# A change to a kernel

A Trainium2 kernel in Tile. Each change is traced through the code before it is run; then its result is given, and at the end why.

## The inputs

From the reference program:

~~~python
D_MODEL = 1024
BATCH = 1
SEQ = 1024
DEPTH = 2
DEC_BATCH = 8
DEC_SEQ = 8
PAST_LEN = 8192
PAGE_SIZE = 128
N_MIXERS = 2
N_A = (DEPTH + N_MIXERS - 1) // N_MIXERS
N_B = DEPTH // N_MIXERS
N_META = 16
EPS = 1e-6
GDN_HEADS = 8
GDN_DK = 128
GDN_DV = 128
GDN_KEY = GDN_HEADS * GDN_DK
GDN_VAL = GDN_HEADS * GDN_DV
GDN_CONV_CH = 2 * GDN_KEY + GDN_VAL
GDN_PROJ = GDN_CONV_CH + GDN_VAL + 2 * GDN_HEADS
GDN_CONV_W = 4
GDN_CHUNK = 64
POOL_WINDOWS = (2, 4, 8, 16)
POOL_GROUPS = 4
POOL_GW = D_MODEL // POOL_GROUPS
POOL_BUF = max(POOL_WINDOWS) - 1
D_FF = 2816
FFN_CONV_W = 3
kernel_name = 'gdn_pool_convffn_hybrid_step'
_drawn_inputs = setup_inputs
def setup_inputs(seed: int = 0) -> dict:
    key = jax.random.key(seed)
    ks = jax.random.split(key, 22)
    def nrm(k, shape, s):
        return jax.random.normal(k, shape, jnp.float32) * s
    dt = jnp.exp(jax.random.uniform(ks[12], (N_A, GDN_HEADS), jnp.float32,
                                    minval=math.log(1e-3), maxval=math.log(1e-1)))
    return {
        'x_prompt': nrm(ks[0], (BATCH, SEQ, D_MODEL), 1.0),
        'x_sample': nrm(ks[1], (DEC_BATCH, DEC_SEQ, D_MODEL), 1.0),
        'state_gdn_conv': nrm(ks[2], (N_A, DEC_BATCH, GDN_CONV_W - 1, GDN_CONV_CH), 1.0),
        'state_gdn_rec': nrm(ks[3], (N_A, DEC_BATCH, GDN_HEADS, GDN_DK, GDN_DV), GDN_DK ** -0.5),
        'state_pool': nrm(ks[4], (N_B, DEC_BATCH, POOL_BUF, D_MODEL), 1.0),
        'state_ffn_conv': nrm(ks[5], (DEPTH, DEC_BATCH, FFN_CONV_W - 1, 2 * D_FF), 1.0),
        'meta_tokens': nrm(ks[6], (N_META, D_MODEL), 1.0),
        'norm_mix': 1.0 + nrm(ks[7], (DEPTH, D_MODEL), 0.02),
        'norm_ffn': 1.0 + nrm(ks[8], (DEPTH, D_MODEL), 0.02),
        'gdn_w_in': nrm(ks[9], (N_A, D_MODEL, GDN_PROJ), D_MODEL ** -0.5),
        'gdn_conv_w': nrm(ks[10], (N_A, GDN_CONV_W, GDN_CONV_CH), GDN_CONV_W ** -0.5),
        'gdn_A_log': jnp.log(jax.random.uniform(ks[11], (N_A, GDN_HEADS), jnp.float32, minval=1.0, maxval=16.0)),
        'gdn_dt_bias': dt + jnp.log(-jnp.expm1(-dt)),
        'gdn_norm_w': 1.0 + nrm(ks[13], (N_A, GDN_DV), 0.02),
        'gdn_w_out': nrm(ks[14], (N_A, GDN_VAL, D_MODEL), GDN_VAL ** -0.5),
        'pool_w': nrm(ks[15], (N_B, POOL_GROUPS, POOL_GW, POOL_GW), POOL_GW ** -0.5),
        'pool_scale': 1.0 + nrm(ks[16], (N_B, D_MODEL), 0.05),
        'ffn_w_up': nrm(ks[17], (DEPTH, D_MODEL, 2 * D_FF), D_MODEL ** -0.5),
        'ffn_conv_w': nrm(ks[18], (DEPTH, FFN_CONV_W, 2 * D_FF), FFN_CONV_W ** -0.5),
        'ffn_conv_b': nrm(ks[19], (DEPTH, 2 * D_FF), 0.01),
        'ffn_w_down': nrm(ks[20], (DEPTH, D_FF, D_MODEL), D_FF ** -0.5),
        'norm_final': 1.0 + nrm(ks[21], (D_MODEL,), 0.02),
    }
def setup_inputs(seed=0):
    import zlib
    import numpy as np
    out = dict(_drawn_inputs(seed))
    spreads = {}
    factors = {'gdn_norm_w': 12.524,
     'ffn_conv_b': 6.699,
     'norm_final': 20.646,
     'norm_ffn': 2.773,
     'pool_scale': 11.184}
    for name, (base, spread) in spreads.items():
        noise = np.random.default_rng([zlib.crc32(name.encode()), seed]).standard_normal(out[name].shape)
        drawn = base * np.exp(spread * noise) if base else spread * noise
        out[name] = __import__('jax').numpy.asarray(drawn.astype(out[name].dtype))
    for name, factor in factors.items():
        out[name] = (out[name] * factor).astype(out[name].dtype)
    return out
~~~

## The kernel

This version passes the check below. Parts that the changes do not touch are left out, as marked.

~~~python
import heapq
import itertools
from contextlib import ExitStack
import numpy as np
import concourse.bass as bass
import concourse.tile as tile
from concourse import mybir
F32 = mybir.dt.float32
F32R = mybir.dt.float32r
AF = mybir.ActivationFunctionType
ALU = mybir.AluOpType
PSUM = bass.MemoryType.PSUM
DRAM = bass.MemoryType.DRAM
P = 128
D = 1024
KT = 8
N_META = 16
SEQ = 1024
NPR = N_META + SEQ
NSEQ = 8
LS = 8
NSA = NSEQ * LS
NT = NPR + NSA
CH = 368
NCH = 3
PC2 = NPR - 2 * CH
NTP = 1152
NU = 9
H = 8
FF = 2816
NPAIR = 22
NUP = 44
EPS = 1e-6
NEG = -1e30
GROUPS = ((0, 3), (3, 3), (6, 3))
NEWTON = ((0, 3), (3, 3), (6, 2))
GW = 384
PROWS = 10
TAIL0 = 1024
INV = 2.6
NTAIL = N_META + NSA
C_NM0, C_NF0, C_NM1, C_NF1, C_NFIN, C_PSC = 0, 8, 16, 24, 32, 40
C_GCW = 48
C_GNW = 144
C_FCW = 145
C_FCB = C_FCW + 2 * NUP * 3
C_ALOG = C_FCB + 2 * NUP
C_DTB = C_ALOG + 1
NCV = C_DTB + 1
K_ONE, K_PR = 0, 128
NCK = 128 + 64
K_ID, K_MF, K_MT, K_RB = 0, 128, 256, 384
NCM = 384 + 9
class Slots:
    def __init__(self):
        self.t = 0
        self.n = 0
        self.q = []
    def tick(self):
        self.t += 1
        while self.q and self.q[0][0] <= self.t:
            heapq.heappop(self.q)[2]()
    def drain(self):
        while self.q:
            self.t = max(self.t, self.q[0][0])
            heapq.heappop(self.q)[2]()
    def spawn(self, gen, prev=None):
        job = Job(gen, prev)
        def step(at):
            if not job.done:
                d = job.step()
                if d is not None:
                    self.n += 1
                    heapq.heappush(self.q, (at + d, self.n, lambda: step(at + d)))
        step(self.t)
        return job
class Job:
    def __init__(self, gen, prev=None):
        self.gen, self.done, self.prev = gen, False, prev
    def step(self):
        if self.prev and not self.prev.done:
            return 1
        d = next(self.gen, None)
        self.done = d is None
        return d
    def finish(self):
        if self.prev:
            self.prev.finish()
        while not self.done:
            self.step()
class Stream:
    def __init__(self, nc, slots, seq, pool, tag, bufs, stages, delay=8):
        self.nc, self.slots, self.seq = nc, slots, seq
        self.pool, self.tag, self.bufs, self.stages, self.delay = pool, tag, bufs, stages, delay
        self.st, self.parts, self.spare = {}, {}, []
        self.nf = self.ns = self.low = 0
    def need(self, i):
        while self.ns <= i:
            if self.nf == self.ns:
                self._fetch()
            self._prep()
    def prep(self, most=2):
        while most and self.ns < min(self.nf, self.low + self.bufs) \
                and self.slots.t - self.st[self.ns][1] >= self.delay:
            self._prep()
            most -= 1
    def free(self, low):
        self.low = low
        for i in [i for i in self.parts if i < low]:
            del self.parts[i]
        self.fetch()
    def fetch(self, n=0):
        while self.nf < min(self.ns + (n or self.stages), len(self.seq)):
            self._fetch()
    def _prep(self):
        st = self.st.pop(self.ns)[0]
        hi = self.pool.tile([P, 512], F32R, tag=self.tag + "h", name="whi", bufs=self.bufs)
        lo = self.pool.tile([P, 512], F32R, tag=self.tag + "l", name="wlo", bufs=self.bufs)
        self.nc.scalar.copy(hi, st)
        self.nc.gpsimd.tensor_tensor(lo, st, hi.bitcast(F32), op=ALU.subtract)
        self.parts[self.ns] = (hi, lo)
        self.ns += 1
    def _fetch(self):
        st = self.spare.pop() if self.spare else \
            self.pool.tile([P, 512], F32, tag=self.tag + "s", name="wst", bufs=self.stages)
        self.nc.sync.dma_start(out=st, in_=self.seq[self.nf])
        self.st[self.nf] = (st, self.slots.t)
        self.nf += 1
# ... lines 129 to 131 left out
    def deficit(f, x):
        return f[1] * min(1.0, (x - f[2]) / (f[3] - f[2])) - f[4]
# ... lines 134 to 153 left out
def build(nc, tc, I, O, stop=None):
    es = ExitStack()
    V, A, G, T, SY = nc.vector, nc.scalar, nc.gpsimd, nc.tensor, nc.sync
    slots = Slots()
    def pool(name, bufs=1, ctx=es, space=None, side=None):
        kw = {"reuse_waits": "tile", "side": side}
        if space == DRAM:
            kw = {"space": space}
        elif space == PSUM:
            kw = {"space": space, "reuse_waits": "tile"}
        return ctx.enter_context(tc.tile_pool(name=name, bufs=bufs, **kw))
    per = pool("per")
    dr = pool("dr", space=DRAM)
    cv = per.tile([P, NCV], F32, name="cv")
    ck = per.tile([P, NCK], F32, name="ck")
    epsc = per.tile([P, 1], F32, name="epsc")
    V.memset(epsc, EPS)
    onec = per.tile([P, 1], F32, name="onec")
# ... lines 172 to 174 left out
    cm = mixp.tile([P, NCM], F32, name="cm")
    ident = cm[:, K_ID:K_ID + P]
    ones = ck[:, K_ONE:K_ONE + P]
    hhi = hlo = None
    def new_h(ctx):
        nonlocal hhi, hlo
        hp = pool("hp", 1, ctx)
        hhi = hp.tile([P, KT, NT], F32R, name="hhi")
        hlo = hp.tile([P, KT, NT], F32R, name="hlo")
    def col(c):
        return cv[:, c:c + 1]
    def ck_(c):
        return slice(c * CH, (c + 1) * CH)
    def v3(a, t=P):
        return a.rearrange("p (u t) -> p u t", t=t)
    def flat(a):
        return a.rearrange("p u t -> p (u t)")
    table = [None]
    def lnexp():
        if table[0] != "ln":
            A.preload_act_table_set("natural_log_exp_and_others")
        table[0] = "ln"
    def silu(out, in_, f=AF.Silu):
        table[0] = None
        A.activation(out, in_, f)
    def mm3(ps, hi, lo, kts, rhi, rlo, start=True, stop=True, tick=2):
        n = len(kts)
        for j, (w, k) in enumerate(kts):
            ws = slice(w * P, (w + 1) * P)
            T.matmul(ps, hi[:, ws], rhi(k), start=start and j == 0, stop=False)
            T.matmul(ps, hi[:, ws], rlo(k), start=False, stop=False)
            T.matmul(ps, lo[:, ws], rhi(k), start=False, stop=stop and j == n - 1)
            if tick and (j + 1) % tick == 0:
                slots.tick()
    def hview(c):
        return (lambda k: hhi[:, k, ck_(c)]), (lambda k: hlo[:, k, ck_(c)])
    KALL = [(k, k) for k in range(KT)]
    def rstd_steps(xc, tp, psp, tag, out, pace=1):
        acc = tp.tile([P, 2, CH], F32, tag="nac", name="nac")
        sqs = []
        for i in range(4):
            sq = tp.tile([P, 2, CH], F32, tag="nsq", name="nsq")
# ... lines 217 to 221 left out
        yield pace
        V.tensor_tensor(acc[:, 0, :], acc[:, 0, :], acc[:, 1, :], op=ALU.add)
        yield 2 * pace
        ss = psp.tile([P, 512], F32, tag=tag, name="ss")
        T.matmul(ss[:, :CH], ones, acc[:, 0, :], start=True, stop=True)
        yield 1
        r = tp.tile([P, CH], F32, tag="nr", name="nr")
        lnexp()
        A.activation(r, ss[:, :CH], AF.Ln, bias=epsc, scale=1.0 / D)
        A.activation(r, r, AF.Exp, scale=-0.5)
        out.append(r)
        yield pace
    def norm_steps(xc, wcol, c, tp, psp, tag, pace=1, pace2=1):
        out = []
        yield from rstd_steps(xc, tp, psp, tag, out, pace)
        yield from scale_steps(xc, wcol, c, tp, out[0], pace=pace2)
    def scale_steps(xc, wcol, c, tp, r, even=V, odd=G, pace=1):
        s = ck_(c)
        late = None
        for k in range(KT):
            hf = tp.tile([P, CH], F32, tag="nhf", name="nhf")
            V.scalar_tensor_tensor(hf, xc[:, k, :], col(wcol + k), r, op0=ALU.mult, op1=ALU.mult)
            if late:
                late()
            A.copy(hhi[:, k, s], hf)
            def late(k=k, hf=hf):
                (odd if k % 2 else even).tensor_tensor(hlo[:, k, s], hf, hhi[:, k, s].bitcast(F32),
                                                       op=ALU.subtract)
# ... lines 250 to 252 left out
    kd_d = [dr.tile([P, NTP], F32, name=f"kd{h}") for h in range(H)]
    qd_d = [dr.tile([P, NTP], F32, name=f"qd{h}") for h in range(H)]
    vd_d = [dr.tile([P, NTP], F32, name=f"vd{h}") for h in range(H)]
    zd_d = [dr.tile([P, NTP], F32, name=f"zd{h}") for h in range(H)]
    Qd_d = dr.tile([H, P, NTP], F32, name="Qd")
    xb_d = dr.tile([P, 4096], F32, name="xb")
    xt_d = dr.tile([P, 4096], F32, name="xt")
    x8_d = dr.tile([H, P, P], F32, name="x8")
    grow_d = dr.tile([H, NTP], F32, name="grow")
    brow_d = dr.tile([H, NTP], F32, name="brow")
    cols = mixp.tile([P, NU, 3, H], F32, name="cols")
# ... lines 264 to 266 left out
    ab = pool("ab", 1, ea)
    pg = pool("apg", 4, ea, PSUM)
    px = pool("apx", 4, ea, PSUM)
    AHEAD = 4
# ... lines 271 to 278 left out
    cst = ab.tile([P, 24, NSEQ, 3], F32, name="cst")
    tailp = ab.tile([P, 24, 3], F32, name="tailp")
    tails = ab.tile([P, 24, NSEQ, 3], F32, name="tails")
    def conv_chunk(t, c, ps, dst):
        n = CH if c < 2 else PC2
        b = c * CH
        w = [col(C_GCW + 4 * t + j) for j in range(4)]
        rp = ab.tile([P, 3 + CH + 3 * NSEQ], F32, tag="raw", name="raw", bufs=3)
        V.tensor_copy(rp[:, 0:3], tailp[:, t, :]) if c else V.memset(rp[:, 0:3], 0.0)
        A.copy(rp[:, 3:3 + n], ps[:, :n])
        acc = ab.tile([P, CH], F32, tag="acc", name="acc", bufs=3)
        A.activation(acc, ps[:, :CH], AF.Copy, scale=w[3])
        if c == 2:
            rs = v3(rp[:, 3 + n:], 3 + LS)
# ... lines 293 to 295 left out
        for d in (1, 2, 3):
            V.scalar_tensor_tensor(acc[:, :n], rp[:, 3 - d:3 - d + n], w[3 - d], acc[:, :n],
                                   op0=ALU.mult, op1=ALU.add)
        if c == 2:
            as_ = v3(acc[:, n:CH], LS)
            for d in (1, 2, 3):
                V.scalar_tensor_tensor(as_, rs[:, :, 3 - d:3 - d + LS], w[3 - d], as_,
                                       op0=ALU.mult, op1=ALU.add)
            G.tensor_copy(tails[:, t, :, :], rs[:, :, LS:LS + 3])
        silus.append(lambda: silu(dst[:, b:b + CH], acc))
    silus = []
    def flush(n):
        while len(silus) > n:
            silus.pop(0)()
    busy = []
    def l2norm(dst, kind):
        while busy:
            yield 1
        busy.append(dst)
        sq = ab.tile([P, NT], F32, tag="sq", name="sq")
        rr = ab.tile([P, NT], F32, tag="rr", name="rr")
        A.activation(sq, dst[:, :NT], AF.Square)
        yield 10
        lnexp()
        for c in range(NCH):
            ss = px.tile([P, 512], F32, tag="px", name="ss")
            T.matmul(ss[:, :CH], ones, sq[:, ck_(c)], start=True, stop=True)
            A.activation(rr[:, ck_(c)], ss[:, :CH], AF.Ln, bias=epsc)
        A.activation(rr, rr, AF.Exp, scale=-0.5)
        if kind == "q":
            V.scalar_tensor_tensor(dst[:, :NT], dst[:, :NT], float(P) ** -0.5, rr, op0=ALU.mult, op1=ALU.mult)
# ... lines 327 to 330 left out
    def rows_steps(lg):
        a_ = slice(32, 40)
        R = kp.tile([P, NTP], F32, tag="Q", name="R", bufs=2)
        sm = kp.tile([P, NTP], F32, tag="E", name="sm", bufs=2)
        g = kp.tile([P, NTP], F32, tag="E", name="g", bufs=2)
        t1 = kp.tile([P, NTP], F32, tag="Gb", name="t1")[:, :NT]
        t2 = kp.tile([P, NTP], F32, tag="Bb", name="t2")[:, :NT]
        nA = ab.tile([P, 1], F32, name="nA")
        SY.dma_start(out=sm, in_=I["scanm"])
        G.memset(R, 0.0)
        G.memset(g[a_], 0.0)
        silu(R[0:8, :NT], lg[0:8, :NT], AF.Sigmoid)
        A.activation(t1[a_], lg[a_, :NT], AF.Abs, bias=cv[a_, C_DTB:C_DTB + 1])
        A.activation(t2[a_], lg[a_, :NT], AF.Relu, bias=cv[a_, C_DTB:C_DTB + 1])
        lnexp()
        A.activation(nA[a_], cv[a_, C_ALOG:C_ALOG + 1], AF.Exp)
        A.activation(t1[a_], t1[a_], AF.Exp, scale=-1.0)
        A.activation(t1[a_], t1[a_], AF.Ln, bias=onec[a_])
        yield 2
        V.tensor_scalar(nA[a_], nA[a_], -1.0, None, op0=ALU.mult)
        V.tensor_tensor(t1[a_], t1[a_], t2[a_], op=ALU.add)
        V.tensor_scalar(g[a_, :NT], t1[a_], nA[a_], None, op0=ALU.mult)
        V.tensor_tensor_scan(R[a_], sm[a_], g[a_], 0.0, op0=ALU.mult, op1=ALU.add)
        SY.dma_start(out=brow_d, in_=R[0:8])
        SY.dma_start(out=grow_d, in_=R[a_])
# ... lines 356 to 365 left out
        for g0, gn in GROUPS:
            ps = px.tile([P, 3, P], F32, tag="px", name="pt")
# ... lines 368 to 370 left out
            V.tensor_copy(cols[:, g0:g0 + gn, :, :], pv[:, :, :, 0:8])
        A.activation(cols[:, :, 2, :], cols[:, :, 2, :], AF.Exp)
        yield 1
    def k_steps(h, kT):
        while busy or not rows[0].done or h > 1 and not kj[h - 2].done:
            yield 1
        Gb = kp.tile([P, NTP], F32, tag="Gb", name="Gb")
        Bb = kp.tile([P, NTP], F32, tag="Bb", name="Bb")
        SY.dma_start(out=Gb, in_=grow_d[h:h + 1, :].partition_broadcast(P))
        SY.dma_start(out=Bb, in_=brow_d[h:h + 1, :].partition_broadcast(P))
        E = kp.tile([P, NTP], F32, tag="E", name="E", bufs=2)
        for u in range(NU):
            s = slice(u * P, (u + 1) * P)
            m = cm[:, K_MF:K_MF + P] if u < 8 else cm[:, K_MT:K_MT + P]
            V.scalar_tensor_tensor(E[:, s], Gb[:, s], cols[:, u, 1, h:h + 1], m,
                                   op0=ALU.subtract, op1=ALU.add)
        yield from l2norm(kT, "k")
        A.activation(E, E, AF.Exp)
        G.tensor_tensor(E, E, Bb, op=ALU.mult)
        Q = kp.tile([P, NU, P], F32, tag="Q", name="Q", bufs=2)
        yield 11
        SY.dma_start(out=kd_d[h], in_=kT)
        for g0, gn in GROUPS:
            ps = px.tile([P, 3, P], F32, tag="px", name="kk")
# ... lines 395 to 403 left out
        SY.dma_start(out=Qd_d[h], in_=flat(Q))
    def q_steps(h, qT):
        yield from l2norm(qT, "q")
        yield 8
        SY.dma_start(out=qd_d[h], in_=qT)
    def spill(dd, t):
        yield 2
        SY.dma_start(out=dd, in_=t)
# ... lines 412 to 429 left out
    def inverses(sp):
        Qb = sp.tile([P, 64, 64], F32, name="Qb")
        Qt = sp.tile([P, 16, 16], F32, name="Qt")
# ... lines 433 to 440 left out
        Xa = sp.tile([P, PROWS, 64], F32, name="Xa")
        Xb = sp.tile([P, 64 - PROWS, 64], F32, name="Xb")
        ta = sp.tile([P, PROWS * (64 - PROWS)], F32, name="ta")
        tb = sp.tile([P, 1024], F32, name="tb")
        Xt = sp.tile([P, 16, 16], F32, name="Xt")
        G.memset(tb, 0.0)
        SY.dma_start(out=x8_d.rearrange("h p t -> p h t"), in_=v3(tb))
# ... lines 448 to 453 left out
        XT = Qb.rearrange("p b a -> p a b")
        SY.dma_start(out=xb_d[:, 0:64 * PROWS], in_=flat(Xa))
        SY.dma_start(out=xb_d[:, 64 * PROWS:], in_=flat(Xb))
# ... lines 457 to 461 left out
        SY.dma_start(out=xt_d, in_=flat(Qb))
# ... lines 463 to 466 left out
    def a_begin(i):
        kind, h = order[i]
        if kind == "k":
            if h >= 3:
                kj[h - 3].finish()
        elif len(oj) >= 3:
            oj[-3].finish()
        outs[i] = ab.tile([P, NTP], F32, tag="ko" if kind == "k" else "oo", name="out", bufs=3)
        if kind != "ba":
            G.memset(outs[i][:, NT:], 0.0)
    def a_half(x, ps, c):
        i, m = half[x]
        wa.need(x)
        rh, rl = hview(c)
        hi, lo = wa.parts[x]
        mm3(ps[:, :CH], hi, lo, [(k, 4 * m + k) for k in range(4)], rh, rl, start=m == 0, stop=m == 1)
        if c == NCH - 1:
            wa.free(x + 1)
        wa.prep()
        wa.fetch()
    def a_out(i, c, ps):
        kind, h = order[i]
        if kind == "ba":
            A.copy(outs[i][0:40, ck_(c)], ps[0:40, :CH])
        elif kind == "z":
            silu(outs[i][:, ck_(c)], ps[:, :CH])
        else:
            conv_chunk(tid[i], c, ps, outs[i])
            flush(1)
            return
        flush(0)
    def a_chunk(i, c):
        ps = pg.tile([P, 512], F32, tag="pg", name="ps")
        for m in range(2):
            a_half(2 * i + m, ps, c)
        a_out(i, c, ps)
    def a_first(c):
        pss = [pg.tile([P, 512], F32, tag="pg", name="ps") for i in range(AHEAD)]
        for m in range(2):
            for i in range(AHEAD):
                a_half(AHEAD * m + i, pss[i], c)
                if m:
                    a_out(i, c, pss[i])
                    if c == NCH - 1 and i == 0:
                        a_done(0)
    def a_done(i):
        kind, h = order[i]
        dst = outs.pop(i)
        if kind == "ba":
            rows.append(slots.spawn(rows_steps(dst)))
            oj.append(rows[0])
        elif kind == "k":
            kj.append(slots.spawn(k_steps(h, dst)))
        elif kind == "q":
            oj.append(slots.spawn(q_steps(h, dst)))
        else:
            oj.append(slots.spawn(spill((vd_d if kind == "v" else zd_d)[h], dst)))
    with ExitStack() as en:
        np_ = pool("np", 2, en)
        class TP:
            def tile(self, shape, dt, tag, name):
                return np_.tile(shape, dt, tag=tag, name=name, bufs={"nhf": 4, "nsq": 3, "nac": 1, "nr": 2}[tag])
        tp = TP()
        xcs = []
        def xload(c, n):
            xcs.append(np_.tile([P, KT, CH], F32, tag="xc", name="xc"))
            for k in range(0, KT, n):
                SY.dma_start(out=xcs[c][:, k:k + n, :], in_=I["xT"][c][:, k:k + n, :])
        lnexp()
        SY.dma_start(out=ck, in_=I["ctab"])
        xload(0, 2)
        SY.dma_start(out=cv, in_=I["cvec"])
        for nm in ("sq", "rr"):
            t = ab.tile([P, NT], F32, tag=nm, name=nm)
# ... lines 541 to 544 left out
        SY.dma_start(out=cm, in_=I["cmat"])
        SY.dma_start(out=cst, in_=I["gcs"])
        rs = [[] for c in range(NCH)]
        def rstd(c, pace=1):
            return rstd_steps(xcs[c], tp, px, "px", rs[c], pace)
        def scale(c, pace=1):
            yield from scale_steps(xcs[c], C_NM0, c, tp, rs[c][0], odd=G if c else V, pace=pace)
        first, second = Job(rstd(0)), Job(rstd(1))
# ... lines 553 to 557 left out
        wa.need(1)
        job = Job(scale(0))
        for x in range(2, 2 * AHEAD):
            job.step()
            if x % 2 and x < 7:
                second.step()
            wa.need(x)
        job.finish()
        for i in range(AHEAD):
            a_begin(i)
        xload(2, 4)
        def upto(job, n, then):
            while not job.done:
                yield n
                job.step()
            yield from then
        job = slots.spawn(upto(second, 1.6, scale(1, 0.25)))
        a_first(0)
        job.finish()
        job = slots.spawn(itertools.chain(rstd(2, 1.4), scale(2, 0.25)))
        a_first(1)
        job.finish()
    ek = ExitStack()
    kp = pool("kp", 1, ek)
# ... lines 582 to 589 left out
    def load(h):
        t = heads.setdefault(h, {})
        for nm in "GBkqv":
            t[nm] = cl.tile([P, NTP], F32, tag="l" + nm, name="l" + nm)
        SY.dma_start(out=t["G"], in_=grow_d[h:h + 1, :].partition_broadcast(P))
        SY.dma_start(out=t["B"], in_=brow_d[h:h + 1, :].partition_broadcast(P))
        for nm, src in (("q", qd_d), ("k", kd_d), ("v", vd_d)):
            SY.dma_start(out=t[nm], in_=src[h])
    def load2(h):
        t = heads.setdefault(h, {})
        t["Q"] = cl.tile([P, 8, P], F32, tag="lQ", name="lQ", bufs=2)
        t["T8"] = cl.tile([P, 1, P], F32, tag="l8", name="l8", bufs=2)
        SY.dma_start(out=flat(t["Q"]), in_=Qd_d[h][:, 0:TAIL0])
        for a in range(2):
            b = slice(64 * a, 64 * a + 64)
            for d, src in ((Tbd, xt_d), (Xbd, xb_d)):
                SY.dma_start(out=d[b, :, b],
                             in_=src[64 * a + 8 * h:64 * a + 8 * h + 8, :].rearrange("u (j t) -> j u t", t=64))
        SY.dma_start(out=t["T8"][:, 0, :], in_=x8_d[h])
    pend = []
    def flush_pend():
        while pend:
            pend.pop(0)()
    def pause(cost):
        yield cost
        flush_pend()
    def newton(h, psp, tag):
        Q = heads[h]["Q"]
        def mm(g0, gn, lh, rh):
            ps = psp.tile([P, 3, P], F32, tag=tag, name="nw")
            for u in range(gn):
                T.matmul(ps[:, u, :], lh[:, u, :], rh[:, u, :], start=True, stop=True)
            return ps[:, :gn, :]
        ms = []
        for g0, gn in NEWTON:
            m = cl.tile([P, 3, P], F32, tag="nm", name="nm", bufs=3)[:, :gn, :]
            ps = mm(g0, gn, Q[:, g0:g0 + gn, :], Tbd[:, g0:g0 + gn, :])
            pend.append(lambda m=m, ps=ps: A.copy(m, ps))
            ms.append(m)
            yield from pause(0.22 * gn)
        for (g0, gn), m in zip(NEWTON, ms):
            g = slice(g0, g0 + gn)
            p2 = mm(g0, gn, m, Xbd[:, g, :])
            pend.append(lambda g=g, p2=p2: V.scalar_tensor_tensor(Q[:, g, :], Xbd[:, g, :], 2.0, p2,
                                                                  op0=ALU.mult, op1=ALU.subtract))
            yield from pause(0.22 * gn)
    def after_inverses():
# ... lines 637 to 640 left out
        Xbd = cl.tile([P, 8, P], F32, name="Xbd")
        Tbd = cl.tile([P, 8, P], F32, name="Tbd")
# ... lines 643 to 649 left out
    def background(budget):
        nonlocal bg
        credit[0] += budget
        while bg and credit[0] > 0:
            c = next(bg, None)
            if c is None:
                bg = ()
                slots.spawn(after_inverses())
            else:
                credit[0] -= c
    bg = sub = None
    credit = [0.0]
    for i in range(AHEAD, len(order)):
        a_begin(i)
        for c in range(NCH):
            a_chunk(i, c)
            if c == 0 and i > AHEAD:
# ... lines 667 to 677 left out
    SY.dma_start(out=O["gconv_p"], in_=tailp)
    SY.dma_start(out=O["gconv_s"], in_=tails)
# ... lines 680 to 686 left out
    xT = xp.tile([P, KT, NT], F32, name="xT")
    cw = pool("cw", 1)
    NG = 6
    ENDS = ((2, 6), (6, 2))
    units, items = [], []
    wdl = [(None, 2 * p + j, m) for p in range(H // 2) for m in range(2) for j in range(2)]
    for l, (m0, m1) in enumerate(ENDS):
        for p0, p1 in ((0, m0), (m0, NPAIR - m1), (NPAIR - m1, NPAIR)):
            prs = range(p0, p1)
            if p0 == m0:
                for i in prs:
                    units += [(l, i, hf, c) for hf in range(2) for c in range(NCH)]
                    w = [[len(wdl)], [len(wdl) + 1]]
                    wdl += [(l, i, 0), (l, i, 1)]
                    items += [(l, (i,), c, w) for c in range(NCH)]
                continue
            for c in range(NCH):
                units += [(l, i, hf, c) for i in prs for hf in range(2)]
                for i in prs[::2]:
                    w = []
                    for m in range(2):
                        w.append([len(wdl), len(wdl) + 1])
                        wdl += [(l, i, m), (l, i + 1, m)]
                    items.append((l, (i, i + 1), c, w))
    wul, utile = [], []
    for l, i, hf, c in units:
        if not wul or wul[-1] != (l, i, hf):
            wul.append((l, i, hf))
        utile.append(len(wul) - 1)
    wd = Stream(nc, slots, [(I["w_out"][i] if l is None else I["w_dn"][l, i])[:, 512 * m:512 * m + 512]
                            for l, i, m in wdl], cw, "d", 4, 2)
    def gtile(nm):
        return cw.tile([P, GW], F32R, tag=nm, name=nm, bufs=NG)
# ... lines 720 to 726 left out
    kbm = c1.tile([P, NTP + 80], F32, name="kbm")
    qdm = c1.tile([P, NTP + 80], F32, name="qdm")
    Sall = c1.tile([P, NU, P], F32, name="Sall")
    kdm = c1.tile([P, NU, P], F32, name="kdm")
    G.memset(kbm, 0.0)
    G.memset(qdm, 0.0)
    S2 = [c1.tile([P, P], F32, name=f"S{i}") for i in range(2)]
    passed = [0] * H
    oready = {}
    def prep(h):
        t = heads[h]
        Gb, Bb = t["G"], t["B"]
        eGl = c2.tile([P, 17], F32, tag="eGl", name="eGl")
        A.activation(eGl[:, 0:8], Gb[:, 127:1024:128], AF.Exp)
        A.activation(eGl[:, 8:17], Gb[:, NPR - 1:NT:LS], AF.Exp)
        t["eGl"] = eGl
        for nm in ("kb", "qdd", "kd", "bv", "AT"):
            t[nm] = {}
        for gi, (g0, gn) in enumerate(GROUPS):
# ... lines 746 to 748 left out
            def tl(nm):
                return c2.tile([P, gn, P], F32, tag=nm, name=nm, bufs=5)
            E = c1.tile([P, 3, P], F32, tag="E", name="E", bufs=2)
            eG = c1.tile([P, 3, P], F32, tag="eG", name="eG", bufs=2)
            A.activation(eG, v3(Gb[:, s]), AF.Exp)
            for u in range(gn):
                m = cm[:, K_MF:K_MF + P] if g0 + u < 8 else cm[:, K_MT:K_MT + P]
                V.scalar_tensor_tensor(E[:, u, :], Gb[:, (g0 + u) * P:(g0 + u + 1) * P],
                                       cols[:, g0 + u, 1, h:h + 1], m, op0=ALU.subtract, op1=ALU.add)
            yield from pause(0.15)
            A.activation(E, E, AF.Exp)
            qd = tl("qd")
            G.tensor_tensor(qd, v3(t["q"][:, s]), eG, op=ALU.mult)
# ... lines 762 to 764 left out
            ps = pq.tile([P, 3, P], F32, tag="pq", name="qk")
# ... lines 766 to 768 left out
            AT = tl("AT")
            pend.append(lambda: V.tensor_tensor(AT, ps, E, op=ALU.mult))
            yield from pause(0.22 * gn)
            for nm, src, ci in (("kd", "k", 2), ("bv", "v", 0)):
                pt = pq.tile([P, 3, P], F32, tag="pq", name="tr")
# ... lines 774 to 777 left out
                def evac():
                    for u in range(gn):
                        A.activation(d[:, u, :], pt[:, u, :], AF.Copy, scale=cols[:, g0 + u, ci, h:h + 1])
                pend.append(evac)
                yield from pause(0.11 * gn)
            t["kb"][g0], t["qdd"][g0], t["AT"][g0] = kb, qd, AT
    def zload(h):
        heads[h]["z"] = zs = c1.tile([P, NTP], F32, tag="lz", name="lz", bufs=2)
        SY.dma_start(out=zs, in_=zd_d[h])
    def chain(h):
# ... lines 788 to 790 left out
        SY.dma_start(out=Sall[:, 1:, :], in_=I["srec"][h])
        later = Slots()
        S = None
        def gated(gi, op):
# ... lines 795 to 798 left out
            sq = c2.tile([P, GW], F32, tag="osq", name="osq")
            osb = c2.tile([P, GW], F32, tag="osb", name="osb")
            A.activation(sq, of, AF.Square)
            yield 1
            V.scalar_tensor_tensor(osb, of, col(C_GNW), zs[:, s], op0=ALU.mult, op1=ALU.mult)
            yield 1
            ss = pq.tile([P, 512], F32, tag="pq", name="ss")
            T.matmul(ss[:, :GW], ones, sq, start=True, stop=True)
            yield 1
            A.activation(sq, ss[:, :GW], AF.Ln, bias=epsc, scale=1.0 / P)
            yield 1
            A.activation(sq, sq, AF.Exp, scale=-0.5)
            yield 1
            V.tensor_tensor(osb[:, :n], osb[:, :n], sq[:, :n], op=ALU.mult)
            yield 1
            while len(oready) >= NG:
                if not next(wo):
                    slots.tick()
            ohi, olo = gtile("ghi"), gtile("glo")
# ... lines 818 to 820 left out
        def step():
            flush_pend()
            slots.tick()
            later.tick()
        for gi, (g0, gn) in enumerate(GROUPS):
            op = po.tile([P, 3, P], F32, tag="po", name="op")
            while g0 not in t["AT"]:
                next(cur)
            kb, qd, kd, bv, AT = (t[nm][g0] for nm in ("kb", "qdd", "kd", "bv", "AT"))
            if gi == 2:
# ... lines 831 to 836 left out
            for u in range(gn):
                c = g0 + u
                TT = t["Q"][:, c, :] if c < 8 else t["T8"][:, 0, :]
                if c == 8 and h + 1 < H:
                    zload(h + 1)
                if c == 8 and h + 2 < H:
                    while not nwj[h + 1]:
                        next(cur, None)
                    load2(h + 2)
                R = bv[:, u, :]
                if c > 0:
                    pp = pc.tile([P, 3 * P], F32, tag="pc", name="pp")
# ... lines 849 to 854 left out
                    R = c2.tile([P, P], F32, tag="R", name="R")
# ... lines 856 to 864 left out
                pv = pc.tile([P, 3 * P], F32, tag="pc", name="pv")
                T.matmul(pv[:, :P], TT, R, start=True, stop=True)
                vn = c2.tile([P, 1, P], F32, tag="vn", name="vn")
# ... lines 868 to 870 left out
                if c < 8:
                    pS = pc.tile([P, 3 * P], F32, tag="pc", name="pS")
# ... lines 873 to 876 left out
                    else:
                        V.scalar_tensor_tensor(Sn, S, eGl[:, c:c + 1], pS[:, :P], op0=ALU.mult, op1=ALU.add)
                    S = Sn
                    T.matmul(op[:, u, :], vn[:, 0, :], AT[:, u, :], start=c == 0, stop=True)
                    step()
                    yield 1.0
                else:
                    T.matmul(op[:, u, :], vn[:, 0, :], AT[:, u, :], start=False, stop=True)
                    for i in range(3):
                        pS = pc.tile([P, 3 * P], F32, tag="pc", name="pS")
# ... lines 887 to 889 left out
                        for b in range(3 * i, 3 * i + 3):
                            V.scalar_tensor_tensor(Sall[:, b, :], Sall[:, b, :], eGl[:, 8 + b:9 + b],
                                                   pS[:, (b % 3) * P:(b % 3 + 1) * P], op0=ALU.mult, op1=ALU.add)
                        if i == 0:
                            later.spawn(gated(gi, op))
# ... lines 895 to 899 left out
        SY.dma_start(out=O["grec_p"][h], in_=Sall[:, 0, :])
        SY.dma_start(out=O["grec_s"][h], in_=Sall[:, 1:, :])
# ... lines 902 to 904 left out
    def wouts(psum):
        for p in range(H // 2):
            hs = (2 * p, 2 * p + 1)
            for g in range(3):
# ... lines 909 to 912 left out
                s = slice(g * GW, g * GW + n)
                for m in range(KT):
                    x = 4 * p + 2 * (m // 4)
                    wd.low = x if g == 2 else 4 * p
# ... lines 917 to 919 left out
                    for j, (ohi, olo, _) in enumerate(os_):
# ... lines 921 to 923 left out
                        if j == 0:
                            yield from pause(0.49)
                    pend.append(lambda m=m, s=s, ps=ps, n=n: V.tensor_tensor(xT[:, m, s], xT[:, m, s], ps[:, :n],
                                                                           op=ALU.add))
                    wd.prep(1)
                    if m == KT - 1:
                        for h in hs:
                            del oready[h, g]
                        if hs[1] == H - 1:
                            flush_pend()
                            done.append(g)
                    yield from pause(0.49)
    lnexp()
    nwj = [None] * (H + 2)
    cur = None
    def nxt(h):
        nonlocal cur
        if h == 0:
            yield from prep0
            load(1)
            wd.fetch()
            for c in range(NCH):
                SY.dma_start(out=xT[:, :, ck_(c)], in_=I["xT"][c])
            yield from newton(1, pq, "pq")
        if h + 1 < H:
# ... lines 949 to 958 left out
    while 0 not in heads[0].get("AT", ()):
        next(prep0)
    zload(0)
    load2(1)
    banks = itertools.repeat((pw, "pw"))
    def wbank():
        pl, tag = next(banks)
        return pl.tile([P, 512], F32, tag=tag, name="wo")
    wo = wouts(wbank)
# ... lines 968 to 979 left out
    f1 = pool("f1", 1)
    f2 = pool("f2", 2)
    pg = pool("fpg", 2, space=PSUM)
    pd = pool("fpd", 4, space=PSUM)
    class FT:
        def tile(self, shape, dt, tag, name):
            return f2.tile(shape, dt, tag="sw" if tag == "nac" else tag, name=name,
                                                    bufs={"nhf": 3, "nr": 1}.get(tag))
    ft = FT()
    def xchunk(c):
        return xT[:, :, ck_(c)]
    wu = Stream(nc, slots, [I["w_up"][l, i + NPAIR * hf][:, 512 * m:512 * m + 512]
                            for l, i, hf in wul for m in range(2)], pool("fu", side="right"), "u", 5, 3)
    CR = 2 + CH + 2 * NSEQ
    fsts, tps = {}, {}
    def conv(l, n, c, ps, acc):
        m = CH if c < 2 else PC2
        w = [col(C_FCW + (l * NUP + n) * 3 + j) for j in range(3)]
        fst, tp_ = fsts[l], tps[l]
        rp = f2.tile([P, CR], F32, tag="raw", name="raw", bufs=3)
        V.tensor_copy(rp[:, 0:2], tp_[:, n, :]) if c else V.memset(rp[:, 0:2], 0.0)
        A.copy(rp[:, 2:2 + m], ps[:, :m])
        A.activation(acc, ps[:, :CH], AF.Identity, scale=w[2], bias=col(C_FCB + l * NUP + n))
        if c == 2:
            rs = v3(rp[:, 2 + m:], 2 + LS)
            G.tensor_copy(rs[:, :, 0:2], fst[:, n, :, :])
            A.copy(rs[:, :, 2:], v3(ps[:, m:CH], LS))
        V.tensor_copy(tp_[:, n, :], rp[:, m:m + 2])
        for d in (1, 2):
            V.scalar_tensor_tensor(acc[:, :m], rp[:, 2 - d:2 - d + m], w[2 - d], acc[:, :m],
                                   op0=ALU.mult, op1=ALU.add)
        if c == 2:
            as_ = v3(acc[:, m:CH], LS)
            for d in (1, 2):
                V.scalar_tensor_tensor(as_, rs[:, :, 2 - d:2 - d + LS], w[2 - d], as_,
                                       op0=ALU.mult, op1=ALU.add)
            G.tensor_copy(fst[:, n, :, :], rs[:, :, LS:])
    gs = {}
    def up(pos):
        l, i, hf, c = units[pos]
        t = utile[pos]
        ps = pg.tile([P, 512], F32, tag="pg", name="up")
        rh, rl = hview(c)
        for k0 in (0, 4):
            hi, lo = wu.parts[2 * t + k0 // 4]
            mm3(ps[:, :CH], hi, lo, [(k - k0, k) for k in range(k0, k0 + 4)], rh, rl,
                start=k0 == 0, stop=k0 == 4, tick=1)
            if k0 == 0 and (pos + 1 == len(units) or utile[pos + 1] != t):
                wu.free(2 * t + 1)
            wu.prep()
            wu.fetch()
        acc = f2.tile([P, CH], F32, tag=f"acc{hf}", name="acc", bufs=3 - hf)
        conv(l, i + NPAIR * hf, c, ps, acc)
        if hf == 0:
            silu(acc, acc)
            gs[i, c] = acc
        else:
            V.tensor_tensor(acc, acc, gs.pop((i, c)), op=ALU.mult)
            ghi, glo = gtile("ghi")[:, :CH], gtile("glo")[:, :CH]
            A.copy(ghi, acc)
            G.tensor_tensor(glo, acc, ghi.bitcast(F32), op=ALU.subtract)
            gs[l, i, c] = (ghi, glo, pos)
    LAG = 2
    def downs():
        for l, prs, c, w in items:
            while True:
                g = [gs.get((l, i, c)) for i in prs]
                if all(g) and now[0] >= g[-1][2] + LAG:
                    break
                yield 0
            s = ck_(c)
            for m in range(KT):
                ws_ = w[m // 4]
                wd.need(ws_[-1])
                ps = pd.tile([P, 512], F32, tag="pd", name="dn")
                for j, (x, (ghi, glo, _)) in enumerate(zip(ws_, g)):
                    hi, lo = wd.parts[x]
                    mm3(ps[:, :CH], hi, lo, [(m % 4, 0)], lambda k: ghi, lambda k: glo, tick=0,
                        start=j == 0, stop=j == len(g) - 1)
                V.tensor_tensor(xT[:, m, s], xT[:, m, s], ps[:, :CH], op=ALU.add)
                for _ in prs:
                    slots.tick()
                if len(prs) == 1 and c < 2:
                    low = w[0][0]
                else:
                    low = ws_[-1] + 1 if m % 4 == 3 else ws_[0]
                wd.prep(1)
                wd.free(low)
                if m == KT - 1:
                    for i in prs:
                        del gs[l, i, c]
                    if prs[-1] == NPAIR - 1:
                        chain_job(after[l](c))
                yield len(prs)
    HB = 15
    C2W = HB + PC2 + NSEQ * (HB + LS)
    hist = f1.tile([P, KT, HB], F32, name="hist")
    G.memset(hist, 0.0)
    ready = {}
    def mixer_steps(c):
        out = []
        xc = xchunk(c)
        wt = {}
        def wload(g):
            wt[g] = f2.tile([P, 512], F32, tag="wpl", name="wpl")
            SY.dma_start(out=wt[g], in_=I["w_pool"][g // 2][:, 512 * (g % 2):512 * (g % 2) + 512])
        psts = {}
        def pload(k):
            psts[k] = f2.tile([P, NSEQ, HB], F32, tag="pst", name="pst")
            SY.dma_start(out=psts[k], in_=I["pst"][:, k, :, :])
        wload(0)
        wload(1)
        if c == 2:
            pload(0)
            pload(1)
        yield from rstd_steps(xc, ft, pd, "pd", out, 6)
        r = out[0]
        n = CH if c < 2 else PC2
        L = HB + CH if c < 2 else C2W
        s = ck_(c)
        pls = []
        def mix(g):
            for m in range(2):
                k = 2 * g + m
                ps = pd.tile([P, 512], F32, tag="pd", name="pool")
                for i in range(2):
                    b = (2 * i + m) * P
                    T.matmul(ps[:, :CH], wt[g][:, b:b + P], pls[2 * g + i], start=i == 0, stop=i == 1)
                V.scalar_tensor_tensor(xT[:, k, s], ps[:, :CH], col(C_PSC + k), xT[:, k, s],
                                       op0=ALU.mult, op1=ALU.add)
            if g < 2:
                wload(g + 2)
        for g in range(4):
            win = 2 << g
            k0 = 2 * g
            for k in (k0, k0 + 1):
                hb = flat(f2.tile([P, 2, CH], F32, tag="nsq", name="hb"))[:, :C2W]
                V.tensor_copy(hb[:, 0:HB], hist[:, k, :])
                V.scalar_tensor_tensor(hb[:, HB:HB + n], xc[:, k, :n], col(C_NM1 + k), r[:, :n],
                                       op0=ALU.mult, op1=ALU.mult)
                if c == 2:
                    hs = v3(hb[:, HB + n:], HB + LS)
                    G.tensor_copy(hs[:, :, 0:HB], psts.pop(k))
                    if k + 2 < KT:
                        pload(k + 2)
                    V.scalar_tensor_tensor(hs[:, :, HB:], v3(xc[:, k, n:], LS), col(C_NM1 + k), v3(r[:, n:], LS),
                                           op0=ALU.mult, op1=ALU.mult)
                    SY.dma_start(out=O["pool_s"][:, k, :, :], in_=hs[:, :, LS:])
                V.tensor_copy(hist[:, k, :], hb[:, n:n + HB])
                s_prev, w = hb, 1
                yield 2
                while w < win:
                    s_new = flat(f2.tile([P, 2, CH], F32, tag="sw", name="sw"))[:, :C2W]
                    a = 2 * w - 1
                    V.tensor_tensor(s_new[:, a:L], s_prev[:, a:L],
                                    s_prev[:, a - w:L - w], op=ALU.add)
                    s_prev = s_new
                    w *= 2
                    yield 2
                pl = f2.tile([P, CH], F32, tag="nhf", name="pl", bufs=3)
                V.scalar_tensor_tensor(pl[:, :n], s_prev[:, HB:HB + n], 1.0 / win, hb[:, HB:HB + n],
                                       op0=ALU.mult, op1=ALU.subtract)
                if c == 0:
                    pr = ck[:, K_PR + 16 * g:K_PR + 16 * g + 16]
                    V.tensor_tensor(pl[:, 0:16], s_prev[:, HB:HB + 16], pr, op=ALU.mult)
                    V.tensor_tensor(pl[:, 0:16], pl[:, 0:16], hb[:, HB:HB + 16], op=ALU.subtract)
                if c == 2:
                    V.scalar_tensor_tensor(v3(pl[:, n:], LS), v3(s_prev[:, HB + n:], HB + LS)[:, :, HB:], 1.0 / win,
                                           hs[:, :, HB:], op0=ALU.mult, op1=ALU.subtract)
                pls.append(pl)
                yield 2
                if k == k0 and g:
                    mix(g - 1)
        yield 8
        mix(3)
        yield 2
        if c == 2:
            SY.dma_start(out=O["pool_p"], in_=hist)
        out = []
        yield from rstd_steps(xc, ft, pd, "pd", out, 4)
        ready[c] = slots.spawn(scale_steps(xc, C_NF1, c, ft, out[0], odd=V, pace=4))
    def fin_steps(c):
        out = []
        yield from rstd_steps(xchunk(c), ft, pd, "pd", out, 3)
        for k in range(KT):
            V.scalar_tensor_tensor(xT[:, k, ck_(c)], xT[:, k, ck_(c)], col(C_NFIN + k), out[0],
                                   op0=ALU.mult, op1=ALU.mult)
            if k % 4 == 3:
                SY.dma_start(out=O["yT"][c][:, k - 3:k + 1, :], in_=xT[:, k - 3:k + 1, ck_(c)])
                yield 1
    jobs = []
    def chain_job(gen):
        jobs.append(slots.spawn(gen, jobs[-1] if jobs else None))
    after = (mixer_steps, fin_steps)
    wu.free(0)
    started = 0
    banks = itertools.cycle(((pw, "pw"), (pd, "pd")))
    for _ in wo:
        slots.tick()
        wu.prep()
        wu.fetch()
        while started < len(done):
            jobs.append(slots.spawn(norm_steps(xchunk(started), C_NF0, started, ft, pd, "pd", 2.5, 2),
                                    jobs[-1] if jobs else None))
            started += 1
    now = [0]
    dn = downs()
    for pos, (l, i, hf, c) in enumerate(units):
        now[0] = pos
        if i == 0 and hf == 0:
            if c == 0:
                tps[l] = f1.tile([P, NUP, 2], F32, tag="ftp", name="ftp")
                fsts[l] = f1.tile([P, NUP, NSEQ, 2], F32, tag="fst", name="fst")
                SY.dma_start(out=fsts[l], in_=I["fcs"][l])
            jobs[3 * l + c].finish()
            if l:
                ready[c].finish()
        if hf:
            while sum(len(x) == 3 for x in gs) >= NG:
                next(dn)
        wu.need(2 * utile[pos] + 1)
        up(pos)
        wu.free(2 * utile[min(pos + 1, len(units) - 1)])
        if (i, hf, c) == (NPAIR - 1, 1, NCH - 1):
            SY.dma_start(out=O["ffn_p"][l], in_=tps[l])
            SY.dma_start(out=O["ffn_s"][l], in_=fsts[l])
            if stop == "F0":
                return es
        n = 0
        while n < 4:
            d = next(dn, 0)
            n += d
            if not d:
                break
    for _ in dn:
        now[0] += 1
    for j in jobs:
        j.finish()
    slots.drain()
    return es
_F = np.float32
def _shape_constants():
# ... lines 1222 to 1233 left out
    for g in range(4):
        ct[:, K_PR + 16 * g:K_PR + 16 * g + 16] = 1.0 / np.minimum(2 << g, np.arange(16) + 1.0)
    sm = np.ones((P, NTP), _F)
    sm[:, 0:NPR:P] = 0.0
    sm[:, NPR:NT:LS] = 0.0
    sm[:, NT:] = 0.0
    return ct, cm, sm
def _layout(v):
    f = {k: np.asarray(a) for k, a in v.items()}
    x = np.concatenate([f["meta_tokens"], f["x_prompt"][0], f["x_sample"].reshape(NSA, D)], axis=0)
    xT = x.reshape(NCH, CH, KT, P).transpose(0, 3, 2, 1)
    def tiles(w, nt):
        return w.reshape(KT, P, nt, P).transpose(2, 1, 0, 3).reshape(nt, P, KT * P)
    w = f["gdn_w_in"][0]
    ba = np.zeros((D, P), _F)
# ... lines 1249 to 1252 left out
    def fm(a):
        a = a.reshape(a.shape[:-1] + (a.shape[-1] // P, P))
        return np.moveaxis(a, (-1, -2), (0, 1))
    for c, a in ((C_NM0, f["norm_mix"][0]), (C_NF0, f["norm_ffn"][0]), (C_NM1, f["norm_mix"][1]),
                 (C_NF1, f["norm_ffn"][1]), (C_NFIN, f["norm_final"]), (C_PSC, f["pool_scale"][0])):
        cv[:, c:c + KT] = fm(a)
    cv[:, C_GCW:C_GCW + 96] = fm(f["gdn_conv_w"][0]).reshape(P, 96)
    cv[:, C_GNW] = f["gdn_norm_w"][0]
# ... lines 1261 to 1266 left out
    arr = {
        "xT": xT,
        "w_in": w_in,
        "w_out": f["gdn_w_out"][0].reshape(H, P, D),
        "w_up": np.stack([tiles(f["ffn_w_up"][l], NUP) for l in range(2)]),
        "w_dn": f["ffn_w_down"].reshape(2, NPAIR, P, D),
        "w_pool": f["pool_w"][0].reshape(2, 2, 2, P, 256).transpose(0, 3, 1, 2, 4).reshape(2, P, D),
        "cvec": cv,
# ... lines 1275 to 1283 left out
_OUT = {
    "yT": (NCH, P, KT, CH),
    "gconv_p": (P, 24, 3),
    "gconv_s": (P, 24, NSEQ, 3),
    "grec_p": (H, P, P),
    "grec_s": (H, P, NSEQ, P),
    "pool_p": (P, KT, 15),
    "pool_s": (P, KT, NSEQ, 15),
    "ffn_p": (2, P, NUP, 2),
    "ffn_s": (2, P, NUP, NSEQ, 2),
}
def _returned(o):
    def tm(a):
        a = np.moveaxis(a, (0, 1), (-1, -2))
        return np.ascontiguousarray(a).reshape(a.shape[:-2] + (-1,))
    y = o["yT"].transpose(0, 3, 2, 1).reshape(NT, D)
    c = np.ascontiguousarray
    return (
# ... lines 1302 to 1312 left out
def program(arrays, stop=None):
    import concourse.bacc as bacc
    nc = bacc.Bacc("TRN2", target_bir_lowering=False, num_devices=1)
    I = {n: nc.dram_tensor("i_" + n, a.shape, F32, kind="ExternalInput").ap() for n, a in arrays.items()}
    O = {n: nc.dram_tensor("o_" + n, s, F32, kind="ExternalOutput").ap() for n, s in _OUT.items()}
    with tile.TileContext(nc) as tc:
        with tc.manual_schedule():
            build(nc, tc, I, O, stop).close()
    return nc
def kernel(**inputs):
    from concourse.bass_utils import run_bass_kernel_spmd
    arrays = _layout(inputs)
    nc = program(arrays)
    r = run_bass_kernel_spmd(nc, [{"i_" + n: a for n, a in arrays.items()}], core_ids=[0])
    return _returned({n: np.asarray(r.results[0]["o_" + n]) for n in _OUT})
~~~

## The check

Each version is built for the chip and then run in the instruction-level simulator with its race detector on. The run must end, and the outputs must be finite and agree with the reference within bounds. A version can fail by a data race, a semaphore race, a deadlock, NaN or inf, wrong values, a read of memory that it has not written, or a refusal by the build. The simulator fills memory that was never written with NaN and refuses most reads of bytes that still belong to an earlier tile. Tile gives a tile its slot at its first write; tiles of one tag take their slots in the order in which the code first writes them, while other ready work may be reordered; a deadlock over slots is found when the kernel is built. The race detector takes semaphore waits and drains, with what follows from them, as order. Queue order serves between TensorE's matmuls and transposes, except in the row-tile case below; on another engine it does not order a compute instruction's write after an earlier compute instruction's read, whatever the distance. It also counts as data races, when nothing orders them, two engines on one PSUM bank and 32-partition quadrant, reads included; two matmuls from different row tiles of one tiling mode into one bank and quadrant; and two Pool instructions in which different Q7 cores both read or both write the same 16 partitions, the cores being counted from each operand's start partition. A wait on an engine's compute instruction covers its earlier compute instructions. Most reads of SBUF or PSUM bytes last written under another tensor's name are refused, padding included.

## Change 1, to the kernel above

~~~diff
--- before.py
+++ after.py
@@ -1048,6 +1048,7 @@
                     break
                 yield 0
             s = ck_(c)
+            last = fin_last() if (l, prs[-1], c) == (1, NPAIR - 1, NCH - 1) else None
             for m in range(KT):
                 ws_ = w[m // 4]
                 wd.need(ws_[-1])
@@ -1057,6 +1058,8 @@
                     mm3(ps[:, :CH], hi, lo, [(m % 4, 0)], lambda k: ghi, lambda k: glo, tick=0,
                         start=j == 0, stop=j == len(g) - 1)
                 V.tensor_tensor(xT[:, m, s], xT[:, m, s], ps[:, :CH], op=ALU.add)
+                if last:
+                    next(last)
                 for _ in prs:
                     slots.tick()
                 if len(prs) == 1 and c < 2:
@@ -1068,7 +1071,9 @@
                 if m == KT - 1:
                     for i in prs:
                         del gs[l, i, c]
-                    if prs[-1] == NPAIR - 1:
+                    if last:
+                        next(last, None)
+                    elif prs[-1] == NPAIR - 1:
                         chain_job(after[l](c))
                 yield len(prs)
     HB = 15
@@ -1167,6 +1172,39 @@
             if k % 4 == 3:
                 SY.dma_start(out=O["yT"][c][:, k - 3:k + 1, :], in_=xT[:, k - 3:k + 1, ck_(c)])
                 yield 1
+    def fin_last():
+        s = ck_(NCH - 1)
+        sqs = []
+        x2 = f2.tile([P, 2, CH], F32, tag="sw", name="xw")
+        xw = {5: f2.tile([P, 512], F32, tag="wpl", name="xw")[:, :CH], 6: x2[:, 0, :], 7: x2[:, 1, :]}
+        ss = pg.tile([P, 512], F32, tag="pg", name="ss")
+        def add(k):
+            T.matmul(ss[:, :CH], ones, sqs[k], start=k == 0, stop=k == KT - 1)
+        for k in range(KT):
+            sq = f2.tile([P, CH], F32, tag="nhf", name="sq", bufs=3)
+            A.activation(sq, xT[:, k, s], AF.Square)
+            sqs.append(sq)
+            if k in xw:
+                A.activation(xw[k], xT[:, k, s], AF.Copy, scale=col(C_NFIN + k))
+            if k >= 2:
+                add(k - 2)
+            yield
+        add(KT - 2)
+        add(KT - 1)
+        for j in jobs:
+            j.finish()
+        r = f2.tile([P, CH], F32, tag="nr", name="r", bufs=1)
+        lnexp()
+        A.activation(r, ss[:, :CH], AF.Ln, bias=epsc, scale=1.0 / D)
+        A.activation(r, r, AF.Exp, scale=-0.5)
+        for k, n in ((5, 1), (0, 2), (6, 1), (2, 2), (7, 1), (4, 1)):
+            for i in range(k, k + n):
+                if i in xw:
+                    G.tensor_tensor(xT[:, i, s], xw[i], r, op=ALU.mult)
+                else:
+                    V.scalar_tensor_tensor(xT[:, i, s], xT[:, i, s], col(C_NFIN + i), r, op0=ALU.mult, op1=ALU.mult)
+            SY.dma_start(out=O["yT"][NCH - 1][:, k:k + n, :], in_=xT[:, k:k + n, s])
+        yield
     jobs = []
     def chain_job(gen):
         jobs.append(slots.spawn(gen, jobs[-1] if jobs else None))
~~~

### Trace

**1. The diff, hunk by hunk.**
- `downs`, before the m loop: creates generator `last` only for the item with (l, prs[-1], c) = (1, 21, 2).
- `downs`, after the xT add: one `next(last)` per m.
- `downs`, at m == KT-1: `next(last, None)` replaces `chain_job(fin_steps(2))` for that item.
- New `fin_last`: f2 tags "sw", "wpl", "nhf" and "nr", one "pg" PSUM bank, xT columns 736:1104, and six DMAs to `O["yT"][2]`.

**2. Which item matches, and is it last?** For l = 1, ENDS gives (6, 2), so the ranges are 0..6, 6..20 and 20..22. The third range makes one item per c, with prs (20, 21). The c = 2 item is the last entry of `items`. `downs` is sequential, so every other contribution to xT[:, :, 736:1104] has already been emitted. Within the item, both pairs accumulate into one `ps`, and a single `V.tensor_tensor` finishes block m. The square of block k = m is therefore taken from a final value.

**3. Generator count.** The first `next` runs setup and k = 0. The `next` at m = 3 runs k = 3 and `add(1)`. The `next` at m = 7 runs k = 7 and `add(5)`, then yields. `next(last, None)` leaves the loop, runs `add(6)` and `add(7)`, then the tail, and stops at the final yield. All code has been emitted by then. A generator object is truthy, so `if last` holds. For other items `last` is None, and `elif` keeps the old chaining. `jobs` is bound before `downs` is first advanced, so the closure resolves.

**4. Does `j.finish()` re-enter a running generator?** `downs` is advanced only by the main unit loop and `for _ in dn`, never from a job in `slots`. Entries left in `slots.q` test `if not job.done`. `jobs` holds three norm jobs, three mixers and fin_steps for c = 0 and 1. All can finish, since none waits for c = 2.

**5. "nhf", three slots.** sq0, sq1 and sq2 fill them. `add(0)` is emitted at k = 2, after sq2. sq3 then needs the slot of sq0, whose only reader is already ahead of it in the code. At k = 7, sq7 needs the slot of sq4, read by `add(4)` at k = 6. Former tenants are `hf` and `pl`; `ready[2].finish()` and `jobs[5].finish()` ran before the l = 1, c = 2 units. No cycle arises here.

**6. "sw", two slots, shared with the `nac` of fin_steps.** x2 is first written at k = 6. Could it pin a slot that a job still needs, while r waits for that job? Each fin job uses one `acc`, and fin(1) is chained behind fin(0), so fin(0)'s ones matmul precedes fin(1)'s first write in the code. If x2 falls between them, fin(1)'s acc takes fin(0)'s slot, whose last printed reader is already emitted. If both accs come first, x2 takes the earlier one, also fully read. x2 is released after the Pool multiplies, and nothing emitted before them waits for it. Some rstd_steps lines are left out (217 to 221). The printed ones show a single acc.

**7. "wpl" and "nr".** The wpl tenants were pool weights, whose mixers are finished. xw[5] uses columns 0:368 of 512; exactly those are written by `A.activation(xw[k], ...)` and read by Pool. "nr" has one slot. fin(1)'s r has its last V reader emitted by `j.finish()`, and the new r is first written after that line. The slot wait points backwards in the code.

**8. PSUM bank "pg".** Does `up` still need its two banks? The item waits for `gs[1, 21, 2]`, which the last unit stores, so no `up` tile follows. `add(0)` has start=True and takes a bank whose previous ACT readers are earlier; Tile carries the release wait. The other matmuls between the adds write "pd" banks. The Trainium skill's page "PSUM — Partial Sum Buffer" says that `first_mm` clears bits only in its own bank and quadrants, so the dn groups' starts do not disturb the sum in ss. ACT reads ss after `add(7)` has stop=True, a dependency on the final write that Tile synchronises. No other engine touches this bank at that time.

**9. The sum.** Eight ones matmuls over 128 partitions each sum all 1024 squares. Ln with scale 1/D and bias `epsc`, then Exp with -0.5, give the reciprocal root on every partition. Operands are F32 SBUF tiles [128,128] and [128,368], with output [128,368] in one 2 KiB bank.

**10. Tables.** Square and Copy are emitted while `table[0]` may be "ln" or None. The Trainium skill's ScalarE page lists copy as filler in every set, and says that the back end loads a set before an activation that needs one. Before Ln, `lnexp()` is called after all jobs have been emitted, and no silu follows.

**11. Scaled copies.** For k = 5, 6 and 7, xw = x * norm_final on ACT, then Pool multiplies by r. The others use V with the same product. Could Pool's or V's write to xT overtake ACT's Square or Copy read? r depends on all eight squares through PE. xw[i] is copied by ACT before r on the same engine, and Pool consumes both results. Tile also records the read-then-write pair on xT and emits its wait. Every operand is F32 SBUF starting at partition 0, so Pool never touches PSUM and its cores keep their own partitions.

**12. Do the ACT, PE and V streams form a loop?** At m = 2: the dn matmuls for block 2, V's add, ACT's sq2, then PE's `add(0)`, which needs sq0. PE waits only for work two blocks back. The dn tile four blocks later needs V's read, which is already emitted. `wd.prep` copies sit behind the squares on ACT, and the squares need V adds that follow emitted matmuls. Every arrow points back in emission order.

**13. Output coverage.** The pairs give 5; 0, 1; 6; 2, 3; 7; 4, all eight blocks once. Each DMA follows the multiplies of its blocks, shapes are [128, n, 368] on both sides, and Tile waits for the Pool or V writer. Chunks 0 and 1 remain with fin_steps.

**14. Space.** No new tag appears; [P,2,CH], [P,512] and [P,CH] equal shapes these tags already carry, and ss is a normal "pg" tile. The pools do not grow.

**15. Weighing.** No place led to a failure. The riskiest access is x2 in the shared "sw" slots while fin_steps(1) may be in flight. It is closed by job chaining (`if self.prev and not self.prev.done`), which leaves at most one job's acc active beside it. Next is the early squaring of xT, closed by `items` ending with this very item. The forecast is that the changed version runs to the end and agrees with the reference.

Verdict before the run: it passes the check (chance of passing: 91 in 100).

### Result

The version passed the check.

## Why change 1 passed

A near version deadlocked:

~~~text
DeadlockException: Deadlock detected!
Tile xw_27320 (needed by I-27321, InstActivation from kernel.py::1187) is waiting for a slot of tag 'wpl' of pool 'f2' (bufs=2); all of that tag's slots are held by xw_27293, xw_27307.
If the tiles on a line above must be live at the same time, raise bufs= for their tag or give some of them another tag.
  line 1360, in kernel: nc = program(arrays)
  line 1353, in program: with tile.TileContext(nc) as tc:
~~~

From that version to this one:

~~~diff
--- before.py
+++ after.py
@@ -1175,5 +1175,7 @@
     def fin_last():
         s = ck_(NCH - 1)
-        sqs, xw = [], {}
+        sqs = []
+        x2 = f2.tile([P, 2, CH], F32, tag="sw", name="xw")
+        xw = {5: f2.tile([P, 512], F32, tag="wpl", name="xw")[:, :CH], 6: x2[:, 0, :], 7: x2[:, 1, :]}
         ss = pg.tile([P, 512], F32, tag="pg", name="ss")
         def add(k):
@@ -1183,6 +1185,5 @@
             A.activation(sq, xT[:, k, s], AF.Square)
             sqs.append(sq)
-            if k >= 5:
-                xw[k] = f2.tile([P, 512], F32, tag="wpl", name="xw")[:, :CH]
+            if k in xw:
                 A.activation(xw[k], xT[:, k, s], AF.Copy, scale=col(C_NFIN + k))
             if k >= 2:
@@ -1191,4 +1192,6 @@
         add(KT - 2)
         add(KT - 1)
+        for j in jobs:
+            j.finish()
         r = f2.tile([P, CH], F32, tag="nr", name="r", bufs=1)
         lnexp()
~~~

The place most easily broken is the life of the scaled copies `xw[5]`, `xw[6]` and `xw[7]`. Each is written by ACT in the loop and read only by `G.tensor_tensor(xT[:, i, s], xw[i], r, op=ALU.mult)`. That read needs `r`, which ACT computes after all three copies. So all three must be live together.

The near version took each from tag "wpl" with two slots. The message says so: `xw_27320` waits while `xw_27293` and `xw_27307` hold both. They are released by Pool reads that need `r`, and ACT's Ln and Exp for `r` stand behind the copy that is blocked.

The passing version takes one "wpl" tile for block 5. Blocks 6 and 7 are halves of one [P, 2, CH] "sw" tile, `6: x2[:, 0, :], 7: x2[:, 1, :]`. The long-lived data then holds one of two "wpl" slots and one of two "sw" slots. The mixers that used "wpl" are finished. That leaves one "sw" slot beside `x2` for the `nac` tiles of the fin jobs, which are chained, so at most one of them is in use beside it.

The deciding rule comes from the message: tiles of one tag that must be live at the same time may not exceed its bufs.

The trace in hindsight. The forecast was right. Steps 6 and 7 decided it: they place `x2` and `xw[5]` in "sw" and "wpl" and look at who else needs those slots. Step 7 leaves unsaid that "wpl" has two slots and that `xw[5]` stays live until the multiply by `r`; the near version's run shows that this life is the danger. Step 6 rested partly on the left-out lines of `rstd_steps`; the build finding no slot deadlock settles that doubt. The pass in the simulator settles the values and the output coverage in steps 9 and 13. Behaviour on a chip is not run.

To carry over. When a change computes scaled copies ahead of a factor that arrives later on the same engine, count the copies live at once in each tag against its bufs, together with the other users of that tag still in flight.
